# A change to a kernel

A Trainium2 kernel in Tile for eight cores. Each change is traced through the code before it is run; then its result is given, and at the end why.

## The inputs

From the reference program:

~~~python
D_MODEL = 1024
BATCH = 1
SEQ = 1024
DEPTH = 2
CHUNK = 64
Q_BLOCK = 128
HEAD_DIM = 64
ROPE_THETA = 10000.0
EPS = 1e-6
N_HEADS_TOTAL = D_MODEL // HEAD_DIM
SB_HEADS = N_HEADS_TOTAL // 4
SB_WIDTH = SB_HEADS * HEAD_DIM
SW_HEADS = N_HEADS_TOTAL // 2
SW_KV_HEADS = SW_HEADS // 4
SW_WINDOW = 128
SW_WINDOW_CHUNKS = SW_WINDOW // CHUNK
SW_WIDTH = SW_HEADS * HEAD_DIM
ML_HEADS = N_HEADS_TOTAL // 4
ML_NOPE = HEAD_DIM
ML_ROPE = HEAD_DIM // 2
ML_V = HEAD_DIM
ML_Q_RANK = D_MODEL // 4
ML_KV_RANK = D_MODEL // 8
ML_WIDTH = ML_HEADS * ML_V
MIX_WIDTH = SB_WIDTH + SW_WIDTH + ML_WIDTH
D_FF = 4 * D_MODEL
IN_SB = 3 * SB_WIDTH
IN_SW = SW_WIDTH + 2 * SW_KV_HEADS * HEAD_DIM
IN_ML = ML_Q_RANK + ML_KV_RANK + ML_ROPE
IN_WIDTH = IN_SB + IN_SW + IN_ML
kernel_name = "hybrid_stickbreak_swa_mla_block"
_drawn_inputs = setup_float32
def setup_float32(seed: int = 0) -> dict:
    key = jax.random.key(0)
    ks = jax.random.split(key, 16)
    def nrm(k, shape, scale):
        return jax.random.normal(k, shape, jnp.float32) * scale
    def gain(k, shape):
        return 1.0 + 0.02 * jax.random.normal(k, shape, jnp.float32)
    return {
        "x": nrm(ks[0], (BATCH, SEQ, D_MODEL), 1.0),
        "attn_norm": gain(ks[1], (DEPTH, D_MODEL)),
        "w_in": nrm(ks[2], (DEPTH, D_MODEL, IN_WIDTH), D_MODEL ** -0.5),
        "mla_q_norm": gain(ks[3], (DEPTH, ML_Q_RANK)),
        "mla_kv_norm": gain(ks[4], (DEPTH, ML_KV_RANK)),
        "w_mla_uq": nrm(ks[5], (DEPTH, ML_Q_RANK, ML_HEADS * (ML_NOPE + ML_ROPE)), ML_Q_RANK ** -0.5),
        "w_mla_ukv": nrm(ks[6], (DEPTH, ML_KV_RANK, ML_HEADS * (ML_NOPE + ML_V)), ML_KV_RANK ** -0.5),
        "sink_logits": nrm(ks[7], (DEPTH, SW_HEADS), 0.5),
        "group_norm": gain(ks[8], (DEPTH, MIX_WIDTH)),
        "w_out": nrm(ks[9], (DEPTH, MIX_WIDTH, D_MODEL), MIX_WIDTH ** -0.5),
        "mlp_norm": gain(ks[10], (DEPTH, D_MODEL)),
        "w_mlp_in": nrm(ks[11], (DEPTH, D_MODEL, D_FF), D_MODEL ** -0.5),
        "w_mlp_out": nrm(ks[12], (DEPTH, D_FF, D_MODEL), D_FF ** -0.5),
        "final_norm": gain(ks[13], (D_MODEL,)),
    }
def setup_float32(seed=0):
    import zlib
    import numpy as np
    out = dict(_drawn_inputs(seed))
    spreads = {}
    factors = {'mla_q_norm': 8.0,
     'mla_kv_norm': 4.655,
     'sink_logits': 8.0,
     'group_norm': 3.171,
     'mlp_norm': 3.036,
     'final_norm': 2.711}
    for name, (base, spread) in spreads.items():
        noise = np.random.default_rng([zlib.crc32(name.encode()), seed]).standard_normal(out[name].shape)
        drawn = base * np.exp(spread * noise) if base else spread * noise
        out[name] = __import__('jax').numpy.asarray(drawn.astype(out[name].dtype))
    for name, factor in factors.items():
        out[name] = (out[name] * factor).astype(out[name].dtype)
    return out
def setup_inputs():
    return {k: jnp.asarray(v).astype(jnp.bfloat16) for k, v in setup_float32(0).items()}
~~~

## The kernel

This version passes the check below. Parts that the changes do not touch are left out, as marked.

~~~python
import numpy as np
import ml_dtypes
import concourse.bass as bass
from concourse import mybir
BF = mybir.dt.bfloat16
F32 = mybir.dt.float32
HF = mybir.dt.float16
AF = mybir.ActivationFunctionType
OP = mybir.AluOpType
AX = mybir.AxisListType
EPS = 1e-6
ALL = ("core_a", "core_b", "hbm")
GROUPS = [list(range(8))]
NEG = -30000.0
L = 2
def input_shard_spec():
    return {
        "x": (None, ALL, None),
        "sink_logits": (None, ALL),
        "w_mlp_in": (None, None, ALL),
        "w_mlp_out": (None, ALL, None),
    }
def _const_tables():
    i = np.arange(128)
    ident = np.eye(128)
    negtri = np.where(i[:, None] >= i[None, :], -8.0, 0.0)
    def perm(n):
        p = np.zeros((n, n))
        h = n // 2
        for d in range(h):
            p[d + h, d] = -1.0
            p[d, d + h] = 1.0
        return p
    perm128 = np.zeros((128, 128))
    perm128[:64, :64] = perm(64)
    perm128[64:, 64:] = perm(64)
    permml = np.zeros((128, 128))
    permml[64:96, 64:96] = perm(32)
    common = np.concatenate([ident, negtri, perm128, permml], axis=1)
    half = []
    for h in range(2):
# ... lines 42 to 53 stand in the diff
        ang = pos[None, :] * inv[:, None]
        return np.cos(ang).astype(np.float32), np.sin(ang).astype(np.float32)
    c, s = tab(64)
    csw, ssw = np.tile(c, (4, 1)), np.tile(s, (4, 1))
    c, s = tab(32)
    cml = np.concatenate([np.ones((64, 1024)), c, c, np.zeros((32, 1024))])
# ... lines 60 to 72 stand in the diff
        def __init__(self, eng):
            self.eng = eng
        def __getattr__(self, name):
            fn = getattr(self.eng, name)
            def call(*a, **k):
                i = fn(*a, **k)
                if pinned[0]:
                    tc.keep_in_program_order(i)
                return i
            return call
    V, S, T, G, GP = Ordered(nc.vector), Ordered(nc.scalar), Ordered(nc.tensor), nc.gpsimd, Ordered(nc.gpsimd)
    with tc.sbuf_pool(name="const", bufs=1) as cp, tc.sbuf_pool(name="wts", bufs=1) as wp, \
            tc.sbuf_pool(name="act", bufs=1) as ap, tc.sbuf_pool(name="tmp", bufs=1) as tp, tc.sbuf_pool(name="tmp2", bufs=2) as tp2, \
            tc.psum_pool(name="ps", bufs=1) as pp:
        def warm(n, to):
            for _ in range(n):
                T.matmul(to, ident, common[:, 0:2, :], start=True, stop=True, skip_group_check=True)
        def bank(b, shape=(128, 512), dt=F32, name="bank"):
            return pp.tile(list(shape), dt, tag=f"b{b}", name=name)
        x_tok = ap.tile([128, 1024], BF, tag="o_sw", name="x_tok")
        nc.sync.dma_start(out=x_tok[:], in_=ins["x"][0])
        common = cp.tile([128, 4, 128], HF, name="common")
        nc.sync.dma_start(out=common[:], in_=common_d[:, :].rearrange("p (a b) -> p a b", b=128))
        ident, negtri, perm128, permml = (common[:, j, :] for j in range(4))
        flat = cp.tile([128, 7, 128], HF, name="flat")
        for j, v in enumerate((-8.0, 1.0, 1 / 128, 1 / 256, 1 / 512, 1 / 1024, -NEG / 8)):
            nc.vector.memset(flat[:, j, :], v)
        negones, ones, o128, o256, o512, o1024, big = (flat[:, j, :] for j in range(7))
        exp_set = [S.preload_act_table_set("natural_log_exp_and_others")]
        identb = cp.tile([128, 128], BF, name="identb")
        nc.vector.tensor_copy(identb[:], ident)
        gst = cp.tile([64, 128], BF, name="gst")
        nc.vector.memset(gst[:], 0.0)
        sink1 = cp.tile([1, 2], BF, name="sink1")
        with tc.issue_after(exp_set[0].ins):
            gsa = cp.tile([16, 128], BF, name="gsa")
            nc.scalar.dma_start(out=gsa[:], in_=ins["attn_norm"].rearrange("l (k p) -> (l k) p", p=128))
            for r0, nm, pat in ((48, "mla_q_norm", "l (k p) -> (l k) p"), (52, "mla_kv_norm", "l (k p) -> (l k) p"),
                                (16, "mlp_norm", "l (k p) -> (l k) p"), (32, "group_norm", "l (k p) -> (l k) p"), (56, "final_norm", "(k p) -> k p")):
                src = ins[nm].rearrange(pat, p=128)
                nc.scalar.dma_start(out=gst[r0:r0 + src.shape[0], :], in_=src)
            nc.scalar.dma_start(out=sink1[:], in_=ins["sink_logits"].rearrange("l o -> o l"))
        r_vsw = cp.tile([128, 8, 128], HF, name="r_vsw")
        vwin = cp.tile([128, 8, 128], HF, name="vwin")
        r_vml = cp.tile([128, 8, 128], HF, name="r_vml")
        r_sb = cp.tile([128, 8, 192], HF, name="r_sb")
        r_sw = cp.tile([128, 8, 256], HF, name="r_sw")
        r_ml = cp.tile([128, 8, 128], HF, name="r_ml")
        r_mlq = cp.tile([128, 8, 64], HF, name="r_mlq")
        onesb = cp.tile([128, 128], BF, name="onesb")
# ... lines 123 to 142 stand in the diff
            tc.add_manual_dep(a.ins, b.ins.name, NS, reason="order")
        def act_exp(*a, **k):
            i = S.activation(*a, **k)
            after(i, exp_set[0])
            return i
        SY = mybir.DependencyInfo(mybir.DependencyClass.Sync, mybir.DependencyReason.DATA)
        def load(out, in_, src=None):
            d = nc.sync.dma_start(out=out, in_=in_)
            if src is not None:
                tc.add_manual_dep(d.ins, src.ins.name, SY, reason="prefetch order")
        def alloc_in():
            l = len(Wml)
            Wml.append(wp.tile([128, 8, 416], BF, tag="wml", name=f"wml{l}"))
            Wsb.append(wp.tile([128, 8, 768], BF, tag="wsb", name=f"wsb{l}"))
            Wsw.append(wp.tile([128, 8, 768], BF, tag="wsw", name=f"wsw{l}"))
            Wuq.append(wp.tile([128, 2, 384], BF, tag="wuq", name=f"wuq{l}"))
            Wukv.append(wp.tile([128, 512], BF, tag="wukv", name=f"wukv{l}"))
        def chunks_in(l):
            wv = ins["w_in"][l].rearrange("(k p) n -> p k n", p=128)
            out = []
            for k0 in (0, 4):
                out.append([(Wml[l][:, k0:k0 + 4, :], wv[:, k0:k0 + 4, 1536:1952])])
            out.append([(Wuq[l][:], ins["w_mla_uq"][l].rearrange("(k p) n -> p k n", p=128)), (Wukv[l][:], ins["w_mla_ukv"][l])])
            for t, lo in ((Wsb[l], 0), (Wsw[l], 768)):
                for k0 in (0, 4):
                    out.append([(t[:, k0:k0 + 4, :], wv[:, k0:k0 + 4, lo:lo + 768])])
            return out
        def chunks_out(l):
            Wo.append(wp.tile([128, 8, 1024], BF, tag="wo", name=f"wo{l}"))
            W1.append(wp.tile([128, 8, 512], BF, tag="w1", name=f"w1{l}"))
            W2.append(wp.tile([128, 4, 1024], BF, tag="w2", name=f"w2{l}"))
            out = []
            for t, nm, kc, ks in ((Wo, "w_out", 8, 2), (W1, "w_mlp_in", 8, 4), (W2, "w_mlp_out", 4, 2)):
                wv = ins[nm][l].rearrange("(k p) n -> p k n", p=128)
                for k0 in range(0, kc, ks):
                    out.append([(t[l][:, k0:k0 + ks, :], wv[:, k0:k0 + ks, :])])
# ... lines 179 to 192 left out
        gains = cp.tile([128, 64], F32, name="gains")
        gO = cp.tile([64, L, 16], F32, name="gO")
        def load_gains0():
            gps = bank(0, (128, 16), F32, "gpsa")
            T.matmul(gps[:], gsa[:], ident[0:16, 0:16], start=True, stop=True)
            V.tensor_copy(gains[:, 0:16], gps[:])
        def load_gains():
            gps = bank(0, (128, 64), F32, "gps")
            T.matmul(gps[:], gst[:], ident[0:64, 0:64], start=True, stop=True)
# ... lines 202 to 204 left out
        sinkb = cp.tile([128, 2], F32, name="sinkb")
        sink8 = cp.tile([128, 2], F32, name="sink8")
        def load_sinks():
# ... lines 208 to 210 left out
            V.tensor_scalar(sink8[:], sps[:], 8.0, None, OP.mult)
        def fold_w1(l, ks):
            for k in ks:
                tc.keep_in_program_order(nc.vector.tensor_scalar(W1[l][:, k, :], W1[l][:, k, :], gains[:, 16 + 8 * l + k:17 + 8 * l + k], None, OP.mult))
        def rsqrt_eps(out, ms):
            n = int(np.prod(out.shape[1:]))
            lg = tp.tile([128, 256], F32, tag="lg", name="lg")
# ... lines 218 to 222 left out
        def a2a(pairs, stream, pattern="R p S f -> S p R f", rep=None):
# ... lines 224 to 232 left out
        def scaled(src, col, n, name):
            t = tp2.tile([128, 8, n], F32, tag="xgn", name=name)
            V.tensor_tensor(t[:], src, gains[:, col:col + 8].unsqueeze(2).to_broadcast([128, 8, n]), OP.mult)
            return t
        def joint_rstd(ps, b, name):
            c, n = PIECES[ps[0]][0], sum(PIECES[p][1] for p in ps)
            sq = tp2.tile([128, 8, n], BF, tag=f"sqp{n}", name="sqp_" + name)
            for p in ps:
                o = PIECES[p][0] - c
                S.activation(sq[:, :, o:o + PIECES[p][1]], X[p][:], AF.Square)
# ... lines 243 to 249 left out
        def norm_sq(p, col):
            n = PIECES[p][1]
            sq = tp2.tile([128, 8, n], BF, tag="sqp32", name="sqp")
            S.activation(sq[:], X[p][:], AF.Square)
            xs = scaled(X[p][:], col, n, "xs")
            return [xs, sq, n, None]
        def norm_ms(st):
            _, sq, n, _ = st
            ms = st[3] = bank(5, (128, 256), F32, "msn")
            for k in range(8):
                T.matmul(ms[:, 0:n], o1024, sq[:, k, :], start=(k == 0), stop=(k == 7))
        def norm_out(st, dst):
            xs, _, n, ms = st
# ... lines 263 to 265 left out
            V.tensor_tensor(dst, xs[:], rs[:, 1, :].unsqueeze(1).to_broadcast([128, 8, n]), OP.mult)
        class Proj:
            def __init__(self, l):
                self.l = l
                self.st = {}
                self.hT = ap.tile([128, 8, 128], HF, tag="hT", name="hT")
                self.h = [(0, 64, self.hT[:, :, 0:64]), (64, 64, self.hT[:, :, 64:128]), (0, 128, self.hT[:])]
                self.s_ml = ap.tile([96, 8, 128], HF, tag="s_ml", name="s_ml")
                self.s_mlq = ap.tile([96, 8, 64], HF, tag="s_mlq", name="s_mlq")
                self.s_vml = ap.tile([128, 8, 64], HF, tag="s_vml", name="s_vml")
                self.s_sb = ap.tile([64, 8, 192], HF, tag="s_sb", name="s_sb")
                self.s_vsb = ap.tile([128, 8, 64], HF, tag="s_vsb", name="s_vsb")
                self.s_sw = ap.tile([64, 8, 256], HF, tag="s_sw", name="s_sw")
                self.s_vsw = ap.tile([128, 8, 64], HF, tag="s_vsw", name="s_vsw")
                self.swq = self.sbv = None
                self.wa = tp.tile([128, 5, 128], HF, tag="wa", name="wa")
                self.wb = tp.tile([128, 5, 128], HF, tag="wb", name="wb")
                self.lat = self.sbp = self.sbk = None
            def norm(self, ps):
# ... lines 285 to 287 left out
                for p, x in zip(ps, xs):
                    o, pn = PIECES[p][0] - c, PIECES[p][1]
                    V.tensor_tensor(hT[:, :, o:o + pn], x[:], r[:, o:o + pn].unsqueeze(1).to_broadcast([128, 8, pn]), OP.mult)
            def norm_sq(self, p):
                st = norm_sq(p, 8 * self.l)
                self.st[p] = st
            def norm_ms(self, p):
                norm_ms(self.st[p])
            def norm_out(self, p):
                c, n, hT = self.h[p // 2]
                o, pn = PIECES[p][0] - c, PIECES[p][1]
                norm_out(self.st[p], hT[:, :, o:o + pn])
# ... lines 300 to 342 left out
            def latents(self):
                l, lat = self.l, self.lat
                self.sql = sql = tp.tile([128, 3, 128], BF, tag="sql", name="sql")
                S.activation(sql[:], lat[:, 0:3, :], AF.Square)
                self.kra = kra = tp.tile([96, 2, 128], HF, tag="kra", name="kra")
                V.tensor_tensor(kra[64:96, 0, :], lat[64:96, 3, :], rope[64:96, 2, :], OP.mult)
                V.tensor_tensor(kra[64:96, 1, :], lat[64:96, 3, :], rope[64:96, 3, :], OP.mult)
# ... lines 350 to 356 left out
            def lat_norm(self):
                self.lr = tp.tile([128, 2, 128], F32, tag="lr", name="lr")
                rsqrt_eps(self.lr[:], self.lms[:, 0:2, :])
            def lat_out(self):
                l, lat = self.l, self.lat
                self.cT = cT = tp.tile([128, 3, 128], HF, tag="cT", name="cT")
                for m, gc, li in ((0, 48 + 2 * l, 0), (1, 49 + 2 * l, 0), (2, 52 + l, 1)):
                    V.scalar_tensor_tensor(cT[:, m, :], lat[:, m, :], gains[:, gc:gc + 1], self.lr[:, li, :], OP.mult, OP.mult)
            def evac_sb(self):
                sbp = self.sbp
                sview = self.s_sb[:].rearrange("p (t q h) f -> p t q h f", t=2, q=2)
                for par in range(2):
                    r0 = 64 * par
                    S.copy(sview[:, :, par, :, 128:192], sbp[r0:r0 + 64].rearrange("p t (h f) -> p t h f", h=2))
# ... lines 371 to 373 left out
            def sb_v(self):
                vv = self.s_vsb[:].rearrange("p (j h) f -> p j h f", h=2)
                S.copy(vv[:, :, 0, :], self.sbv[:].rearrange("p (j f) -> p j f", f=64))
                V.tensor_copy(vv[:, :, 1, :], vv[:, :, 0, :])
            def send_sb(self):
                a2a([(r_sb[0:64], self.s_sb[:])], "sb")
            def send_v(self):
                r_vsb = ap.tile([128, 8, 64], HF, tag="r_vsb", name="r_vsb")
                a2a([(r_vsw[:, :, 0:64], self.s_vsw[:]), (r_vsb[:], self.s_vsb[:]), (r_vml[:, :, 0:64], self.s_vml[:])], "v")
                return r_vsb
            def up(self):
# ... lines 385 to 395 left out
                T.matmul(krp[64:96], ident[64:96, 64:96], self.kra[64:96, 0, :], start=True, stop=False)
                T.matmul(krp[64:96], permml[64:96, 64:96], self.kra[64:96, 1, :], start=False, stop=True)
                self.qml, self.kml, self.vml, self.krp = qml, kml, vml, krp
            def sw_rope_q(self, i):
                c, n, _ = self.h[i]
                for dst, ti in ((self.wa, 0), (self.wb, 1)):
                    V.tensor_tensor(dst[:, 0:4, c:c + n], self.swq[:, :, c:c + n], rope[:, ti:ti + 1, c:c + n].to_broadcast([128, 4, n]), OP.mult)
            def sw_rope_k(self):
                for dst, ti in ((self.wa, 0), (self.wb, 1)):
                    V.tensor_tensor(dst[:, 4, :], self.swkv[:, 0, :], rope[:, ti, :], OP.mult)
            def sw_rot(self):
# ... lines 407 to 410 left out
                T.matmul(qrot[:], ident, wa[:, 0:4, :], start=True, stop=False)
                T.matmul(qrot[:], perm128, wb[:, 0:4, :], start=False, stop=True)
                T.matmul(krot, ident, wa[:, 4, :], start=True, stop=False)
                T.matmul(krot, perm128, wb[:, 4, :], start=False, stop=True)
                gv = s_sw[:].rearrange("p (g i) f -> p g i f", g=2)
                S.copy(wview[:, :, 0, 0:128], qrot[0:64])
                for g in range(2):
                    V.tensor_copy(gv[:, g, 0, 128:256], krot[64 * g:64 * g + 64])
                S.copy(wview[:, :, 1, 0:128], qrot[64:128])
                V.tensor_copy(gv[:, :, 1:4, 128:256], gv[:, :, 0:1, 128:256].to_broadcast([64, 2, 3, 128]))
            def sw_v(self):
                gv = self.s_vsw[:].rearrange("p (g i) f -> p g i f", g=2)
                S.copy(gv[:, :, 0, :], self.swkv[:, 1, :].rearrange("p (g f) -> p g f", g=2))
                V.tensor_copy(gv[:, :, 1:4, :], gv[:, :, 0:1, :].to_broadcast([128, 2, 3, 64]))
            def send_sw(self):
                a2a([(r_sw[0:64], self.s_sw[:])], "sw")
            def ml_rope(self):
                qml = self.qml
                self.qa = qa = tp.tile([96, 4, 128], HF, tag="qa", name="qa")
                self.qb = qb = tp.tile([96, 4, 128], HF, tag="qb", name="qb")
                V.tensor_tensor(qb[64:96], qml[64:96], rope[64:96, 3:4, :].to_broadcast([32, 4, 128]), OP.mult)
                V.tensor_tensor(qa[:], qml[0:96], rope[0:96, 2:3, :].to_broadcast([96, 4, 128]), OP.mult)
            def ml_k(self):
                s_ml = self.s_ml
                mview = s_ml[:].rearrange("p (j h) f -> p j h f", h=2)
                S.copy(s_ml[64:96, 0, 0:128], self.krp[64:96])
                S.copy(mview[0:64, :, 0, 0:128], self.kml[0:64])
            def ml_v(self):
                vv = self.s_vml[:].rearrange("p (j h) f -> p j h f", h=2)
                S.copy(vv[:, :, 0, :], self.vml.rearrange("p (j f) -> p j f", f=64))
# ... lines 441 to 446 left out
            def ml_rot(self):
                qrp = bank(6 if self.l else 7, (128, 4, 128), F32, "qrp")
                T.matmul(qrp[0:96], ident[0:96, 0:96], self.qa[:], start=True, stop=False)
                T.matmul(qrp[0:96], permml[64:96, 0:96], self.qb[64:96], start=False, stop=True)
                S.copy(self.s_mlq[:].rearrange("p (j h) f -> p j h f", h=2), qrp[0:96].rearrange("p j (h f) -> p j h f", h=2))
            def send_ml(self):
                a2a([(r_ml[0:96], self.s_ml[:]), (r_mlq[0:96], self.s_mlq[:])], "ml")
        def table(name, behind):
            pre = S.preload_act_table_set(name)
            for i in behind:
                after(pre, i)
            return pre
        pinned[0] = True
        xps = bank(2, (128, 8, 128), BF, "xps")
        for k in range(8):
            T.transpose(xps[:, k, :], x_tok[:, 128 * k:128 * k + 128], identb[:])
        X = []
        for p, (c, n) in enumerate(PIECES):
            X.append(ap.tile([128, 8, n], F32, tag=f"x{p}", name=f"x{p}"))
# ... lines 466 to 469 left out
        warm(8, pr.lat[:, 0:2, :])
        pr.norm((0, 1))
        warm(3, pr.lat[:, 0:2, :])
# ... lines 473 to 483 left out
        for l in range(L):
            if l == 0:
# ... lines 486 to 491 left out
                warm(4, bank(0, name="pre")[:, 0:256].rearrange("p (a b) -> p a b", b=128))
# ... lines 493 to 514 left out
            rO = ap.tile([64, 16, 128], HF, tag="rO", name="rO")
            offs = [(0, 0), (1, 0), (2, 0), (3, 0), (4, 0), (3, 320), (2, 384), (1, 448)]
            zb, zv = {}, {}
            def sb_scores(kbs):
                for kb in kbs:
                    b_, o_ = offs[kb]
                    if b_ not in zb:
                        zb[b_] = bank(b_, name=f"z{b_}")
                    zv[kb] = z = zb[b_][:, o_:o_ + 64 * (8 - kb)]
                    T.matmul(z.rearrange("p (r f) -> p r f", f=64), r_sb[:, kb, 0:128], r_sb[:, kb:8, 128:192], start=(kb < 5), stop=False, skip_group_check=True)
                    T.matmul(z[:, 0:64], ident, sbmask, start=False, stop=True, skip_group_check=True)
            spw = ap.tile([128, 2, 8, 512], HF, tag="ys", name="spw")
            sp, wt = spw[:, 0], spw[:, 1]
            def softplus(kbs):
                for kb in kbs:
                    n = 64 * (8 - kb)
                    i = S.activation(sp[:, kb, 512 - n:512], zv[kb], AF.Softplus, scale=0.125)
                    after(i, spt)
                    sps_i.append(i)
            sps_i = []
            smx = [tp.tile([128, 2, 4], F32, tag=f"smx{i}", name="smx") for i in range(2)]
            swd = [tp.tile([128, 2, 4, 128], BF, tag=f"swd{i}", name="swd") for i in range(2)]
            ptw = [tp.tile([128, 4, 128], HF, tag=f"ptw{i}", name="ptw") for i in range(2)]
            o_sw = ap.tile([64, 8, 128], HF, tag="o_sw", name="o_sw")
            swb = [None, None]
            smb = [tp.tile([128, 2, 4], BF, tag=f"smb{i}", name="smb") for i in range(2)]
            def diag(out, m, eng=V):
                eng.tensor_tensor(out, identb[:].unsqueeze(1).to_broadcast([128, 4, 128]), m.unsqueeze(2).to_broadcast([128, 4, 128]), OP.mult)
            def sw_scores(i):
                swb[i] = bank(6 + i, (128, 4, 128), F32, f"sw{i}")
                for r in range(4 * i, 4 * i + 4):
                    sc = swb[i][:, r % 4, :]
                    T.matmul(sc[64:128, :], r_sw[:, r, 64:128], r_sw[:, r, 128:256], start=True, stop=True, skip_group_check=True)
                    T.matmul(sc[0:64, 0:64], r_sw[:, r, 0:64], r_sw[:, r, 128:192], start=True, stop=True, skip_group_check=True)
                    if r > 0:
                        T.matmul(sc[0:64, 64:128], r_sw[:, r, 0:64], r_sw[:, r - 1, 192:256], start=True, stop=True, skip_group_check=True)
                    else:
                        T.matmul(sc[0:64, 64:128], negones[0:1, 0:64], big[0:1, 0:64], start=True, stop=True, skip_group_check=True)
            def sw_max(i):
                V.reduce_max(smx[i][:, 0], swb[i][:], axis=AX.X)
                V.tensor_scalar(smb[i][:, 0], smx[i][:, 0], sink8[:, l:l + 1], None, OP.max)
                diag(swd[i][:, 0], smb[i][:, 0])
            def sw_sink(i):
                act_exp(smb[i][:, 1], smb[i][:, 0], AF.Exp, bias=sinkb[:, l:l + 1], scale=-0.125)
                diag(swd[i][:, 1], smb[i][:, 1], GP)
            def sw_exp(i):
                st = bank(6 + i, (128, 4, 128), F32, f"swt{i}")
                T.matmul(st[:], negb[:], swd[i][:, 0], start=True, stop=False, skip_group_check=True)
                for r in range(4 * i, 4 * i + 4):
                    sc = st[:, r % 4, :]
                    T.matmul(sc[0:64, :], r_sw[:, r, 128:192], r_sw[:, r, 0:128], start=False, stop=True, skip_group_check=True)
                    T.matmul(sc[64:128, 64:128], r_sw[:, r, 192:256], r_sw[:, r, 64:128], start=False, stop=True, skip_group_check=True)
                    if r > 0:
                        T.matmul(sc[64:128, 0:64], r_sw[:, r - 1, 192:256], r_sw[:, r, 0:64], start=False, stop=True, skip_group_check=True)
                    else:
                        T.matmul(sc[64:128, 0:64], negones[0:1, 0:64], big[0:1, 0:64], start=False, stop=True, skip_group_check=True)
                return act_exp(ptw[i][:], st[:], AF.Exp, scale=0.125)
            def sw_pv(i):
                osw = bank(6 + i, (128, 4, 128), F32, f"osw{i}")
                for r in range(4 * i, 4 * i + 4):
                    oc = osw[:, r % 4, :]
                    T.matmul(oc[:, 64:128], r_vsw[:, r, :], ptw[i][:, r % 4, 64:128], start=(r % 4 == 0), stop=False, skip_group_check=True)
                    T.matmul(oc[:, 0:64], vwin[:, r, :], ptw[i][:, r % 4, 0:64], start=False, stop=False, skip_group_check=True)
                T.matmul(osw[64:128], onesb[:, 0:64], swd[i][:, 1], start=False, stop=True, skip_group_check=True)
                sums = tp2.tile([64, 4, 128], F32, tag="xgn", name="sums")
                act_exp(sums[:], osw[64:128], AF.Ln)
                act_exp(sums[:], sums[:], AF.Exp, scale=-1.0)
# ... lines 582 to 618 stand in the diff
            def sb_weights(kb):
                n = 64 * (8 - kb)
                if kb < 7:
                    T.matmul(zv[kb][:, 64:n], negones, suffix[:, kb, 512 - n + 64:512], start=False, stop=False, skip_group_check=True)
                T.matmul(zv[kb], negtri, sp[:, kb, 512 - n:512], start=False, stop=True, skip_group_check=True)
                return act_exp(wt[:, kb, 512 - n:512], zv[kb], AF.Exp, scale=0.125)
            sqo = ap.tile([64, 16, 128], BF, tag="s_sw", name="sqo")
            rg = tp.tile([128, 3, 128], HF, tag="rg", name="rg")
            oN = ap.tile([128, 8, 128], HF, tag="oN", name="oN")
            rOg = ap.tile([64, 16, 128], HF, tag="rOg", name="rOg")
            wps = []
            GR = ((0, 4, o256), (4, 12, o512), (12, 16, o256))
            gmsb = {}
            def go_sq(g):
                a, b, mat = GR[g]
                gms = gmsb[g] = bank((0, 1, 2)[g], (128, 256), F32, "gms")[:, 0:128]
                G.tensor_tensor(rOg[:, a:b, :], rO[:, a:b, :], gO[:, l, a:b].unsqueeze(2).to_broadcast([64, b - a, 128]), OP.mult)
                V.tensor_tensor(sqo[:, a:b, :], rO[:, a:b, :], rO[:, a:b, :], OP.mult)
            def go_ms(g):
                a, b, mat = GR[g]
                gms = gmsb[g]
                for j in range(a, b):
                    T.matmul(gms[:], mat[0:64, :], sqo[:, j, :], start=(j == a), stop=(j == b - 1))
            def go_rs(g):
                rsqrt_eps(rg[:, g, :], gmsb[g][:])
            def go_n(g):
                a, b, mat = GR[g]
                src = rOg[:, a:b, :].rearrange("p (k q) f -> p k q f", q=2)
                nk = (b - a) // 2
                for par in range(2):
                    V.tensor_tensor(oN[64 * par:64 * par + 64, a // 2:b // 2, :], src[:, :, par, :], rg[0:64, g:g + 1, :].to_broadcast([64, nk, 128]), OP.mult)
            def go_mm(g, hs=(0, 1)):
                a, b, mat = GR[g]
                if not wps:
                    wps.extend(bank(6 + i, (128, 8, 64), F32, f"wps{i}") for i in range(2))
                for h in hs:
                    for m in range(8):
                        for k in range(a // 2, b // 2):
                            T.matmul(wps[h][:, m, :], Wo[l][:, k, 128 * m:128 * m + 128], oN[:, k, 64 * h:64 * h + 64], start=(k == 2 and m == 0), stop=(k == 7), skip_group_check=True)
            def sb_out():
                osb = bank(0, name="osb")
                for kb in range(8):
# ... lines 661 to 667 stand in the diff
                sums = tp2.tile([64, 4, 128], F32, tag="xgn", name="sums")
                flat_s = sums[:].rearrange("p a b -> p (a b)")
                act_exp(flat_s, oml[0][64:128, :], AF.Ln)
                for c in (0, 256):
                    act_exp(flat_s[:, c:c + 256], flat_s[:, c:c + 256], AF.Exp, scale=-1.0)
                    done = V.tensor_tensor(o_ml[:].rearrange("p r f -> p (r f)")[:, c:c + 256], oml[0][0:64, c:c + 256], flat_s[:, c:c + 256], OP.mult)
                a2a([(rO[:, 12:16, :].rearrange("p j (h f) -> p (j h) f", h=2), o_ml[:])], "oml")
                return done
            def warmz(n):
                for _ in range(n):
                    T.matmul(zb[4][:, 256:512].rearrange("p (a b) -> p a b", b=128), ident, common[:, 0:2, :], start=False, stop=True, skip_group_check=True)
            if l == 0:
                sb_scores((2, 6, 3, 5))
                pr.ml_rot()
                pr.ml_dup()
                pr.send_ml()
                pr.ml_v()
                spt = table("softplus", [])
                after(spt, exp_set[0])
                sb_scores((4,))
                softplus((6, 5, 4))
                pr.sw(2)
                pr.sw_rope_k()
                pr.sw_rope_q(2)
                softplus((3, 2))
                warmz(5)
                pr.sw_rot()
                warmz(4)
# ... lines 696 to 700 left out
            else:
# ... lines 702 to 716 left out
                sw_scores(1)
                ml_max(1)
                sw_max(1)
                warmz(4)
            exp_set[0] = table("natural_log_exp_and_others", sps_i)
            suffix = ap.tile([128, 8, 512], HF, tag="yra", name="suffix")
            for kb in range(1, 8):
                G.memset(suffix[:, kb, 64 * kb:64 * kb + 64], 0.0)
            GP.tensor_copy(vwin[0:64, :, 0:64], r_vsw[0:64, :, 0:64])
            GP.tensor_copy(vwin[64:128, 1:8, 0:64], r_vsw[64:128, 0:7, 0:64])
            def suffix_sum(kbs):
                for kb in kbs:
                    n = 64 * (7 - kb)
                    GP.tensor_tensor(suffix[:, kb, 512 - n:512], sp[:, kb + 1, 512 - n:512], suffix[:, kb + 1, 512 - n:512], OP.add)
            suffix_sum((6, 5, 4, 3))
            for i_ in (5, 6, 7):
                feed(sps_i[i_])
            if l == 0:
                ml_max(0)
                ml_max(1)
                pre = bank(6, name="pre")
                warm(8, pre[:, 0:256].rearrange("p (a b) -> p a b", b=128))
                sw_scores(0)
                sw_max(0)
                sw_scores(1)
# ... lines 742 to 786 stand in the diff
            pre = bank(3, name="pre")
            go_sq(2)
            go_ms(2)
            go_mm(0, (1,))
            warm(4, pre[:, 0:256].rearrange("p (a b) -> p a b", b=128))
            fold_w1(l, range(0, 4))
            go_rs(2)
            go_n(2)
            go_mm(2)
            warm(12, pre[:, 0:256].rearrange("p (a b) -> p a b", b=128))
            x1, hx, xg = [], [], []
            hxa = ap.tile([128, 4, 8, 8, 32], BF, tag="ys", name="hxa")
            for p, (c, n) in enumerate(PIECES):
                xg.append(ap.tile([128, 8, n], BF, tag=f"xg{p}", name=f"xg{p}"))
                hx.append(hxa[:, p])
                V.tensor_tensor(xg[p][:], wps[p // 2][:, :, c % 64:c % 64 + n], X[p][:], OP.add)
                with tc.issue_after(sent.ins):
                    a2a([(hx[p], xg[p][:])], f"ag{p}", rep="R p k f -> S p R k f")
            fold_w1(l, range(4, 8))
            for p, (c, n) in enumerate(PIECES):
                x1.append(ap.tile([128, 8, n], F32, tag=f"x1{p}", name=f"x1{p}"))
                pinned[0] = True
                V.tensor_tensor(x1[p][:], wps[p // 2][:, :, c % 64:c % 64 + n], X[p][:], OP.add)
# ... lines 810 to 812 left out
            yra = ap.tile([128, 4, 8, 256], BF, tag="yra", name="yra")
            ysa = ap.tile([128, 2, 8, 8, 32], BF, tag="hm", name="ysa")
            r2 = ap.tile([128, 128], F32, tag="r2", name="r2")
            last = l + 1 == L
            if last:
                oall = wp.tile([128, 8, 1024], BF, tag="wo", name="oall")
            def mlp_norm():
                sq = tp.tile([128, 8, 128], BF, tag="sq", name="sq_mlp")
                for p, (c, n) in enumerate(PIECES):
                    S.activation(sq[:, :, c:c + n], x1[p][:], AF.Square)
                ms2 = bank(5, (128, 256), F32, "ms2")[:, 0:128]
                def fill():
                    for k in range(8):
                        T.matmul(ms2, o1024, sq[:, k, :], start=(k == 0), stop=(k == 7))
                    lg2 = tp.tile([128, 256], F32, tag="lg", name="lg2")
# ... lines 828 to 831 left out
            def mlp_in(p, m):
                c, n = PIECES[p]
                nt = 8 * n
                if m == 0:
                    hms[p] = ap.tile([128, 4, nt], BF, tag=f"hm{p % 2}", name="hm")
# ... lines 837 to 839 left out
                rl = tp2.tile([128, nt], BF, tag="rl", name="rl")
                S.activation(rl[:, 0:nt], hp[:, 0:nt], AF.Relu)
                h_i = V.tensor_tensor(hms[p][:, m, :], rl[:, 0:nt], rl[:, 0:nt], OP.mult)
                if m % 2 == 0:
                    feed(h_i)
            def mlp_out(p, m2):
# ... lines 846 to 857 left out
                else:
                    S.copy(dst, src)
# ... lines 860 to 863 left out
            def pool_sum(p):
                acc = accs[p] = tp2.tile([128, 8, PIECES[p][1]], F32, tag="dl", name="acc")
                acc = acc[:].rearrange("p m f -> p (m f)")
                for r in range(1, 8):
                    if r < 5:
                        mids[p] = summed[p] = G.tensor_tensor(acc, yra[:, p, 0, :] if r == 1 else acc, yra[:, p, r, :], OP.add)
                    else:
                        summed[p] = G.tensor_tensor(acc, yra[:, p, 0, :] if r == 1 else acc, yra[:, p, r, :], OP.add)
            def reduce_piece(p):
# ... lines 873 to 876 left out
                else:
                    red = bank(4, name="red")
                    for r in range(8):
                        T.matmul(red[:, 0:8 * n], identb[:], yra[:, p, r, :], start=(r == 0), stop=(r == 7))
                    dl = tp2.tile([128, 8, n], F32, tag="dl", name="dl")
                V.tensor_tensor(dl[:], red[:, 0:8 * n].rearrange("p (m f) -> p m f", f=n), r2[:, c:c + n].unsqueeze(1).to_broadcast([128, 8, n]), OP.mult)
                X[p] = ap.tile([128, 8, n], F32, tag=f"x{p}", name=f"x{p}")
                V.tensor_tensor(X[p][:], dl[:], x1[p][:], OP.add)
            fin = {}
            def final_sq(p):
                n = PIECES[p][1]
                xs = tp2.tile([128, 8, n], BF, tag="xsb", name="xsb")
                V.tensor_tensor(xs[:], X[p][:], gains[:, 56:64].unsqueeze(2).to_broadcast([128, 8, n]), OP.mult)
                sq = tp2.tile([128, 8, n], BF, tag="sqp32", name="sqf")
                S.activation(sq[:], X[p][:], AF.Square)
                fin[p] = xs, sq
            def final_ms(p):
# ... lines 894 to 898 left out
                if p < 2:
                    ops = bank(4, (128, 8, 128), BF, "ops")
                    ops = [ops[:, 0:4], ops[:, 4:8]]
                else:
                    ops = [bank(b, (128, 4, 128), BF, "ops")[:] for b in ((6, 7), (0, 1))[p - 2]]
                for k in range(8):
                    T.transpose(ops[k // 4][0:n, k % 4, :], xs[:, k, :], identb[:])
                fin[p] = ms, ops
            def final_out(p):
# ... lines 908 to 912 left out
                ofin = fin[p] = ap.tile([128, 1024], BF, tag=("ofin0", "ofin1", "o_sw", "oN")[p], name="ofin")
                S.activation(ofin[c:c + n, 0:512], ops[0][0:n].rearrange("p k f -> p (k f)"), AF.Copy, scale=rs[0:n, 1:2])
                V.tensor_scalar(ofin[c:c + n, 512:1024], ops[1][0:n].rearrange("p k f -> p (k f)"), rs[0:n, 1:2], None, OP.mult)
            def final_send(p):
                c, n = PIECES[p]
                with tc.issue_after(mids[min(p + 1, 2)].ins):
                    a2a([(oall[c:c + n], fin[p][c:c + n, :])], f"ag{p}", rep="R p f -> S p R f")
# ... lines 920 to 923 left out
            def at(p, step, f, *a):
                todo.setdefault((p, step), []).append(do(f, *a))
# ... lines 926 to 929 left out
            if not last:
# ... lines 931 to 935 left out
            for q in range(3):
                at(q + 1, 4, pool_sum, q)
                if q < 2:
# ... lines 939 to 942 left out
                    if last:
# ... lines 944 to 948 left out
            for p in range(NP):
                if p + 1 < NP:
                    seq.append((p + 1, 0))
# ... lines 952 to 954 left out
            for p, st in seq:
                run(p, st)
            if last:
# ... lines 958 to 975 left out
~~~

## The check

Each version is built for the chip and then run in the instruction-level simulator with its race detector on. The run must end, and the outputs must be finite and agree with the reference within bounds. A version can fail by a data race, a semaphore race, a deadlock, NaN or inf, wrong values, a read of memory that it has not written, or a refusal by the build. The simulator fills memory that was never written with NaN and refuses most reads of bytes that still belong to an earlier tile. Tile gives a tile its slot at its first write; tiles of one tag take their slots in the order in which the code first writes them, while other ready work may be reordered; a deadlock over slots is found when the kernel is built.

## Change 1, to the kernel above

~~~diff
--- before.py
+++ after.py
@@ -42,12 +42,16 @@
         k = np.arange(128)[:, None]
         q = np.arange(64)[None, :]
         sb = np.where(k < 64 * h + q, 0.0, NEG)
-        row = np.arange(128)[:, None]
-        kc = np.arange(256)[None, :] // 64
-        lim = np.where(row < 64, h, 2 + h)
-        ml = np.where(kc <= lim, 0.0, NEG)
+        qi = np.arange(512)[None, :] // 64
+        ic = np.arange(16)[:, None]
+        ml = np.zeros((128, 512))
+        ml[97:113] = np.where((qi // 2 == ic // 4) & (ic % 4 > 2 * (qi % 2) + h), NEG, 0.0)
         half.append(np.concatenate([sb, ml], axis=1))
-    half = np.stack(half).reshape(256, 320)
+    half = np.stack(half).reshape(256, 576)
+    kc = np.arange(1024)[None, :] // 64
+    keyrow = np.zeros((17, 1024))
+    keyrow[0] = 64.0
+    keyrow[1:] = np.where(kc == np.arange(16)[:, None], 240.0, 0.0)
     pos = np.arange(1024, dtype=np.float32)
     def tab(dim):
         inv = (1.0 / (np.float32(10000.0) ** (np.arange(0, dim, 2, dtype=np.float32) / np.float32(dim)))).astype(np.float32)
@@ -60,13 +64,14 @@
     sml = np.concatenate([np.zeros((64, 1024)), s, s, np.zeros((32, 1024))])
     rope = np.stack([csw, ssw, cml, sml], axis=1)
     rope = rope.reshape(128, 4, 8, 128).transpose(2, 0, 1, 3).reshape(8 * 128, 512)
-    return common, half, rope
+    return common, half, rope, keyrow
 def kernel(tc, ins, outs):
     nc = tc.nc
     bf = ml_dtypes.bfloat16
-    common_np, half_np, rope_np = _const_tables()
+    common_np, half_np, rope_np, keyrow_np = _const_tables()
     common_d = nc.inline_tensor(common_np.astype(np.float16), name="k_common")
     half_d = nc.inline_tensor(half_np.astype(np.float16), name="k_half")
+    keyrow_d = nc.inline_tensor(keyrow_np.astype(np.float16), name="k_keyrow")
     rope_d = nc.inline_tensor(rope_np.astype(np.float16), name="k_rope")
     pinned = [False]
     class Ordered:
@@ -123,20 +128,22 @@
         negb = cp.tile([128, 128], BF, name="negb")
         epst = cp.tile([128, 1], F32, name="epst")
         nc.vector.memset(epst[:], EPS)
-        half = cp.tile([128, 320], HF, name="half")
+        half = cp.tile([128, 64], HF, name="half")
         rope = cp.tile([128, 4, 128], HF, name="rope")
         pid = nc.gpsimd.partition_id()
         hsel = pid % 2
         nc.gpsimd.dma_start(out=rope[:], in_=rope_d[bass.ds(pid * 128, 128), :].rearrange("p (a b) -> p a b", b=128))
-        nc.gpsimd.dma_start(out=half[:], in_=half_d[bass.ds(hsel * 128, 128), :])
-        sbmask, mlmask = half[:, 0:64], half[:, 64:320]
+        nc.gpsimd.dma_start(out=half[:], in_=half_d[bass.ds(hsel * 128, 128), 0:64])
+        sbmask = half[:]
         nc.gpsimd.memset(onesb[:], 1.0)
         nc.gpsimd.memset(negb[:], -1.0)
         for t in (r_vsw, vwin, r_vml):
             nc.gpsimd.memset(t[:, :, 64:128], 1.0)
         nc.gpsimd.memset(vwin[64:128, 0, :], 0.0)
-        for t, n in ((r_sb, 64), (r_sw, 64), (r_ml, 96), (r_mlq, 96)):
+        for t, n in ((r_sb, 64), (r_sw, 64), (r_ml, 96)):
             nc.gpsimd.memset(t[n:128], 0.0)
+        nc.gpsimd.dma_start(out=r_mlq[96:128], in_=half_d[bass.ds(hsel * 128 + 96, 32), 64:576].rearrange("p (a b) -> p a b", b=64))
+        nc.gpsimd.dma_start(out=r_ml[96:113], in_=keyrow_d[:, :].rearrange("p (a b) -> p a b", b=128))
         Wml, Wsb, Wsw, Wuq, Wukv, Wo, W1, W2 = [], [], [], [], [], [], [], []
         NS = mybir.DependencyInfo(mybir.DependencyClass.NoSync, mybir.DependencyReason.DATA)
         def after(a, b):
@@ -582,37 +589,38 @@
                 V.tensor_tensor(o_sw[:, 4 * i:4 * i + 4, :], osw[0:64], sums[:], OP.mult)
             pt = ap.tile([128, 8, 512], HF, tag="hm", name="pt")
             msc = 96.0 ** -0.5
-            mld = tp.tile([128, 4, 128], BF, tag="mld", name="mld")
+            mld = tp.tile([128, 4], HF, tag="mld", name="mld")
             mmx = tp.tile([128, 4, 4], F32, tag="mmx", name="mmx")
             MP = ((3, 0, 512), (3, 512, 512), (2, 0, 512), (2, 512, 256), (1, 0, 512), (0, 0, 256))
             MB = ((7, 5, 5, 4, 5, 4), (5, 5, 5, 4, 5, 4))[l]
+            rows = {}
             def ml_max(j):
                 i, c, n = MP[j]
-                b = MB[j]
                 last = c + n == 256 * (i + 1)
-                sc = bank(b, (128, 512), F32, f"s{i}{c}")
-                T.matmul(sc[:, 0:n].rearrange("p (b f) -> p b f", f=128), r_mlq[:, 2 * i:2 * i + 2, :].rearrange("p r f -> p (r f)"), r_ml[:, c // 128:(c + n) // 128, 0:128], start=True, stop=not last, skip_group_check=True)
-                if last:
-                    T.matmul(sc[:, n - 256:n], ident, mlmask, start=False, stop=True, skip_group_check=True)
+                if j == 0 and l:
+                    V.memset(r_mlq[96:97], 0.0)
+                sc = bank(MB[j], (128, 512), F32, f"s{i}{c}")
+                T.matmul(sc[:, 0:n].rearrange("p (b f) -> p b f", f=128), r_mlq[:, 2 * i:2 * i + 2, :].rearrange("p r f -> p (r f)"), r_ml[:, c // 128:(c + n) // 128, 0:128], start=True, stop=True, skip_group_check=True)
                 V.reduce_max(mmx[:, i, c // 512:c // 512 + 1], sc[:, 0:n], axis=AX.X)
                 if last:
                     if c:
                         V.tensor_tensor(mmx[:, i, 0:1], mmx[:, i, 0:1], mmx[:, i, 1:2], OP.max)
-                    V.tensor_scalar(mld[:, i, :], identb[:], mmx[:, i, 0:1], -1.0, OP.mult, OP.mult)
+                    V.tensor_scalar(mld[:, i:i + 1], mmx[:, i, 0:1], -1.0 / 64, None, OP.mult)
+                    rows[i] = sc
+            def ml_row(i):
+                T.matmul(rows[i][96:97, 0:128], mld[:, i:i + 1], ident, start=True, stop=True, skip_group_check=True)
+                V.tensor_copy(r_mlq[96:97, 2 * i:2 * i + 2, :], rows[i][96:97, 0:128].rearrange("p (a b) -> p a b", b=64))
             def ml_exp(kbs, b):
                 i = kbs[0] // 2
                 w = 128 * (4 - i)
                 st = bank(b, (128, len(kbs), w), F32, f"mt{kbs[0]}")
                 for a, kb in enumerate(kbs):
-                    sc = st[:, a, :]
-                    T.matmul(sc, onesb[:], mld[:, i:4, :], start=(a == 0), stop=False, skip_group_check=True)
-                    T.matmul(sc, r_ml[:, kb, 0:128], r_mlq[:, 2 * i:8, :], start=False, stop=False, skip_group_check=True)
-                    T.matmul(sc[:, 0:128], mlmask[:, 128 * (kb % 2):128 * (kb % 2) + 128], ident, start=False, stop=True, skip_group_check=True)
+                    T.matmul(st[:, a, :], r_ml[:, kb, 0:128], r_mlq[:, 2 * i:8, :], start=(a == 0), stop=True, skip_group_check=True)
                 return act_exp(pt[:, kbs[0]:kbs[0] + len(kbs), 512 - w:512], st[:], AF.Exp, scale=msc)
             oml = []
             def ml_pv(kbs):
                 if not oml:
-                    oml.append(bank(5, name="oml"))
+                    oml.append(bank(4, name="oml"))
                 for kb in kbs:
                     c = 128 * (kb // 2)
                     T.matmul(oml[0][:, c:512], r_vml[:, kb, :], pt[:, kb, c:512], start=(kb == 7), stop=(kb == 0), skip_group_check=True)
@@ -661,7 +669,7 @@
                     n = 64 * (8 - kb)
                     T.matmul(osb[0:64, 512 - n:512], r_vsb[:, kb, :], wt[:, kb, 512 - n:512], start=(kb == 0), stop=(kb == 7), skip_group_check=True)
                 o_sb = ap.tile([64, 8, 64], HF, tag="o_sb", name="o_sb")
-                S.copy(o_sb[:], osb[0:64, :].rearrange("p (r f) -> p r f", f=64))
+                V.tensor_copy(o_sb[:], osb[0:64, :].rearrange("p (r f) -> p r f", f=64))
                 a2a([(rO[:, 0:4, :].rearrange("p j (h f) -> p (j h) f", h=2), o_sb[:])], "osb")
             def ml_out():
                 o_ml = ap.tile([64, 8, 64], HF, tag="o_ml", name="o_ml")
@@ -742,45 +750,49 @@
                 sw_max(1)
                 warm(4, bank(5, name="pre")[:, 0:256].rearrange("p (a b) -> p a b", b=128))
             feed(sb_weights(7))
+            ml_row(3)
             sb_weights(6)
             sb_weights(5)
             ml_max(2)
             feed(sb_weights(4))
             feed(sw_exp(0))
             sw_sink(0)
-            suffix_sum((2,))
             ml_max(3)
             sw_exp(1)
             sw_sink(1)
-            suffix_sum((1, 0))
+            suffix_sum((2, 1, 0))
             ml_max(4)
             sb_weights(3)
+            ml_row(2)
             ml_max(5)
+            ml_row(1)
+            ml_exp((6, 7), 3)
             sw_pv(0)
-            sb_weights(2)
-            ml_exp((6, 7), 3)
             sw_pv(1)
             a2a([(rO[:, 4:12, :], o_sw[:])], "osw")
+            ml_row(0)
+            sb_weights(2)
+            ml_exp((4, 5), 2)
             sb_weights(1)
-            ml_exp((4, 5), 2)
+            ml_exp((3,), 5)
+            ml_exp((2,), 3)
             sb_weights(0)
-            ml_exp((3,), 4)
-            ml_exp((2,), 3)
+            ml_exp((1,), 1)
+            ml_exp((0,), 2)
+            ml_pv((7, 6, 5, 4))
             sb_out()
-            ml_pv((7, 6, 5, 4))
-            ml_exp((1,), 1)
             go_sq(1)
-            ml_exp((0,), 2)
             go_ms(1)
             go_rs(1)
             ml_pv((3, 2, 1, 0))
-            go_sq(0)
             go_n(1)
-            go_ms(0)
             sent = ml_out()
             feed(sent)
             feed(sent)
-            go_mm(1)
+            go_mm(1, (0,))
+            go_sq(0)
+            go_ms(0)
+            go_mm(1, (1,))
             go_rs(0)
             go_n(0)
             go_mm(0, (0,))
~~~

### Trace

1. Hunks in order.
 - (a) `_const_tables`: `ml` becomes a 128×512 table with rows 97..112 filled. `half` becomes (256, 576). `keyrow` (17, 1024) is new and is returned as a fourth value.
 - (b) `keyrow_d` is a new inline tensor.
 - (c) `half` shrinks to [128, 64] and `mlmask` goes. `r_mlq` leaves the memset loop, and two gpsimd DMAs write `r_mlq[96:128]` and `r_ml[96:113]`.
 - (d) `mld` is [128, 4] fp16. `ml_max` drops the mask matmul, keeps its PSUM tile in `rows[i]`, and memsets `r_mlq[96:97]` in layer 1. `ml_row` is new. `ml_exp` becomes one matmul per `kb`. `oml` moves from bank 5 to bank 4.
 - (e) `o_sb` is copied by VectorE instead of ScalarE.
 - (f) The schedule after `feed(sb_weights(7))` is reordered, with `ml_row(3)`, `(2)`, `(1)`, `(0)` inserted.

2. Tables. Does the new mask equal the old one?
 - Old: query rows below 64 allow key chunks `kc <= h`, the others `kc <= 2 + h`, inside the 256 keys of pair `i`.
 - New: column block `qi` (0..7) is masked for key chunk `ic` when `qi // 2 == ic // 4` and `ic % 4 > 2 * (qi % 2) + h`.
 - For qi=0, h=0, chunks 1, 2, 3 are masked. For qi=1, h=0 it is chunk 3. For qi=7, h=1 the limit is 3 and nothing is masked. These agree with the old table.
 - The product is -30000·240 = -7.2e6 in fp32 PSUM, and both factors fit fp16. Scaled by `msc`, Exp sees about -7e5 and gives 0.

3. Row placement and first writes.
 - Source rows `hsel*128+96` for 32 rows give table rows 96..127: row 96 is zero, 97..112 hold the mask, 113..127 are zero. All of `r_mlq[96:128]` is thus written, shape [32, 8, 64] on both sides.
 - `r_ml[96:128]` is memset, then rows 96..112 take `keyrow`: row 96 is 64.0, row 97+ic is 240 on chunk ic. Tile orders the overlapping writes.
 - The exchange in `send_ml` writes only `r_ml[0:96]` and `r_mlq[0:96]`, so the extra rows survive it. Every contracted row has a writer.

4. `ml_max` values. Row 96 must be zero while the maximum is taken.
 - In layer 0 the DMA leaves zero there. In layer 1, `V.memset(r_mlq[96:97], 0.0)` runs at j=0.
 - `ml_row(i)` writes only columns `2*i:2*i+2`, after the last `ml_max` of that `i`: j=1 for i=3, j=3 for i=2, j=4 for i=1, j=5 for i=0. The maxima are clean.

5. `ml_row` legality and value.
 - The stationary operand is `mld[:, i:i+1]` (K=128, M=1) and the moving operand is `ident` [128, 128], both fp16. The output starts at partition 96, one of the column positions the Trainium skill lists (0/32/64/96).
 - VectorE then copies PSUM partition 96 to SBUF partition 96. The value is -max/64, and 64.0 restores -max in the contraction.
 - The rounding is common to numerator and denominator, so it cancels.

6. PSUM tiles held in `rows`. `bank(b)` takes tag `b{b}` from a pool with `bufs=1`, so a new tile on a tag needs the old one released, and the release depends on every accessor of the old tile. For each `rows[i]`, is a newer tile of its bank written before `ml_row(i)`?
 - i=2: `ml_max(3)` in bank 4; the next bank 4 tile is `ml_max(5)`, after `ml_row(2)`. Clear.
 - i=1: `ml_max(4)` in bank 5; the next is `ml_exp((3,), 5)`, after `ml_row(1)`. Clear.
 - i=0: `ml_max(5)` in bank 4; the next is `oml`, after `ml_row(0)`. Clear.
 - i=3, layer 1: `ml_max(1)` in bank 5, then `sw_max(1)` and `warmz(4)`, which writes `zb[4]`. Then `ml_row(3)`, then `ml_max(2)` in bank 5. Clear in the printed lines.
 - i=3, layer 0: `ml_max(1)` uses `MB[1]` = 5, tile `s3512`. The same branch ends with `warm(4, bank(5, name="pre")[:, 0:256]...)`, kept as context in the last hunk. Only then come `feed(sb_weights(7))` and `ml_row(3)`.

7. Following that case. `pre` on tag b5 gets its slot at the first warm matmul, which needs `s3512` released.
 - The accessors of `s3512` are the score matmul, `V.reduce_max`, and now the matmul and copy of `ml_row(3)`: `T.matmul(rows[i][96:97, 0:128], ...)` and `V.tensor_copy(..., rows[i][96:97, 0:128]...)`.
 - Formerly the last accessor was the `reduce_max`, so `warm` could proceed.
 - Both `warm` and `ml_row` go through `T`, and `call` pins to program order when `pinned[0]` is true. `pinned[0] = True` stands before `xps`, and no printed line sets it false before this point; some lines between are left out.
 - With the pin, `warm` precedes the matmul of `ml_row(3)` on TensorE. `warm` waits for the release of `s3512`, the release waits for `ml_row(3)`, and `ml_row(3)` stands behind `warm`. The cycle closes. Without the pin the `ml_row(3)` matmul could move ahead, but the printed code shows the pin on.

8. The remaining banks.
 - `ml_exp((6, 7), 3)` follows `sb_weights(5)` and `(3)`, the two users of `zb[3]`.
 - `ml_exp((4, 5), 2)` follows `sb_weights(2)` and `(6)`. `ml_exp((1,), 1)` follows `(1)` and `(7)`.
 - `osb` in bank 0 follows `sb_weights(0)`, and `gms` of `go_sq(0)` follows `osb`.
 - In `ml_exp`, `start=(a == 0)` clears the bank's bits once, and the second block finds clear bits and overwrites, as the Trainium skill's PSUM page describes. For (4, 5), 2·256 columns fill exactly one bank.

9. Availability of the max rows. `ml_exp((6, 7))` needs row 3, `(4, 5)` rows 2 and 3, `(3,)` and `(2,)` rows 1..3, and `(1,)` and `(0,)` all four. Each is written earlier in the code.

10. `go_mm` split. The first matmul on each `wps[h]` is group 1 with k=2, m=0, start=True. `go_mm(1, (1,))` still precedes `go_mm(0, (1,))`. The V copy of `o_sb` reads PSUM and writes SBUF, which is legal. `suffix_sum((2, 1, 0))` keeps descending order and precedes `sb_weights(3)`, which is earlier than its consumers need.

11. Weighing. The arithmetic, masks, row writers and later banks hold. The fault is in layer 0: the bank 5 tile of `ml_max(1)` is kept alive for `ml_row(3)` across the `warm` call that claims the same single slot. Under the pinned TensorE order this is a certain slot cycle, expected to be found when the kernel is built. The residual doubt is the left-out handling of `pinned`. The forecast is a deadlock.

Verdict before the run: it deadlocks (chance of passing: 8 in 100).

### Result

The version deadlocked.

~~~text
concourse.bass_interp.DeadlockException: Deadlock detected!
Tile hxa_1037 (needed by I-1041, InstRemoteDMABroadcastHostgenTriggerAnt from kernel.py::231) is waiting for a slot of tag 'ys' of pool 'act' (bufs=1); all of that tag's slots are held by spw_445.
Tile pre_662 (needed by I-663, InstMatmult from kernel.py::83) is waiting for a slot of tag 'b5' of pool 'ps' (bufs=1); all of that tag's slots are held by s3512_616.
Tile yra_1083 (needed by I-1220, InstRemoteDMABroadcastHostgenTriggerAnt from kernel.py::231) is waiting for a slot of tag 'yra' (without tag= or offset=, a tile's tag is its name) of pool 'act' (bufs=1); all of that tag's slots are held by suffix_596.
If the tiles on a line above must be live at the same time, raise bufs= for their tag or give some of them another tag.
Core 0, ins I-664, InstMatmult from kernel.py::83 deadlocked waiting for instruction I-663, InstMatmult from kernel.py::83 to start in instruction I-664
Core 0, ins I-665, InstMatmult from kernel.py::83 deadlocked waiting for instruction I-664, InstMatmult from kernel.py::83 to start in instruction I-665
Core 0, ins I-669, InstDMACopy from kernel.py::157 deadlocked waiting for instruction I-668, InstActivation from kernel.py::83 to complete in instruction I-669
Core 0, ins I-673, InstMatmult from kernel.py::83 deadlocked waiting for instruction I-672, InstMatmult from kernels/tile_own_6
~~~

## Trying a fix

Step 7 of the trace found this cycle, and the message confirms it. `pre_662`, wanted by matmul I-663 on tag `b5`, waits for `s3512_616`, the layer 0 tile of `ml_max(1)` that `ml_row(3)` still needs; I-664 stands behind I-663. The repair can let the warm matmuls run without a second bank 5 tile.

~~~diff
--- before.py
+++ after.py
@@ -749,5 +749,5 @@
                 sw_scores(1)
                 sw_max(1)
-                warm(4, bank(5, name="pre")[:, 0:256].rearrange("p (a b) -> p a b", b=128))
+                warm(4, rows[3][:, 0:256].rearrange("p (a b) -> p a b", b=128))
             feed(sb_weights(7))
             ml_row(3)
~~~

The four warm matmuls now write the tile that bank 5 already holds. They wait for its `reduce_max`, as they did through the slot, and `ml_row(3)` overwrites columns 0 to 127 of row 96 with `start=True` before VectorE copies them. No tile or byte is added, and the later banks recount clean. What remains is a second fault that the deadlock hid, in the mask rows, in fp16 `mld`, or in a left-out line. Chance of passing: 85 in 100.

The patched version passed the check.

The pass confirms that the second bank 5 tile closed the cycle and that no further fault in the rest of change 1 stops the check; the patched version was not run on a chip. The patch cures the fault. All of change 1 stays, and the warm matmuls keep their place. They share a tile with `ml_row(3)`, behind them in TensorE order anyway. By the same rule, calling `ml_row(3)` above the `warm` line in layer 0 would also break the cycle, as long as layer 1 keeps its call after the branch; that was not run.

## Why change 1 failed

The deciding rule is Tile's, and the message states it: a new tile of a tag waits until a slot is free. The `warm` line also stands in the kernel before the change. There the last access to the bank 5 tile was `V.reduce_max`, issued before `warm`, so the slot came free. The `ys` and `yra` lines of the message are likely consequences, with readers of the held tiles stuck behind.

On a chip. The build stops while the instructions are being ordered, so no program exists and nothing reaches a chip.

The trace in hindsight. Steps 6 and 7 decided it, and recounted, they hold. The other three `rows` tiles are used before the next tile of their bank is written. Step 7 rested partly on left-out lines for the state of `pinned`; the message's chain of matmuls, each waiting for the one before it to start, supports an ordered queue there. Step 6's layer 1 case also leaned on a branch printed only in part; the pass of the patched version settles that no such cycle stands there.

To carry over. When a change keeps a tile, in PSUM or in SBUF, for a later access, list every tile of the same tag first written between its old last access and its new one. With one slot, any such tile closes a cycle if pinned engine order or a dependency puts the later access behind its first write, filler matmuls included.
